# A change to a kernel

A Trainium2 kernel in raw Bass. Each change is traced through the code before it is run; then its result is given, and at the end why.

## The inputs

From the reference program:

~~~python
D_MODEL = 1024
BATCH = 1
SEQ = 256
DEPTH = 2
DEC_BATCH = 8
DEC_SEQ = 1
PAST_LEN = 1024
PAGE_SIZE = 128
HEAD_DIM = 64
DSWA_GROUPS = ((128, 1), (512, 4), (2048, 16))
HEADS_PER_GROUP = 2
A_HEADS = HEADS_PER_GROUP * len(DSWA_GROUPS)
A_WIDTH = A_HEADS * HEAD_DIM
A_OUT = HEADS_PER_GROUP * HEAD_DIM
CONV_WIDTH = 384
CONV_K = 3
C_HEADS = 4
C_DK = 64
C_DV = 64
C_WIDTH = C_HEADS * C_DK
CHUNK = 64
N_BRANCH = 3
D_FF = 4 * D_MODEL
ROPE_THETA = 10000.0
EPS = 1e-6
NEG_BIG = -1e30
LB_FLOOR = 1e-30
IN_COLS = 3 * A_WIDTH + 3 * CONV_WIDTH + 4 * C_WIDTH + N_BRANCH * D_MODEL
kernel_name = 'hybrid_dilated_conv_hgrn2_step'
_drawn_inputs = setup_inputs
def setup_inputs(seed: int = 0) -> dict:
    key = jax.random.key(seed)
    ks = jax.random.split(key, 24)
    d = D_MODEL
    def nrm(k, shape, scale=1.0):
        return jax.random.normal(k, shape, jnp.float32) * scale
    def kv_shape(win):
        return (DEPTH, DEC_BATCH, win, 2, HEADS_PER_GROUP, HEAD_DIM)
    return {
        'x_prompt': nrm(ks[0], (BATCH, SEQ, d)),
        'x_sample': nrm(ks[1], (DEC_BATCH, DEC_SEQ, d)),
        'cache_kv_w128': nrm(ks[2], kv_shape(DSWA_GROUPS[0][0])),
        'cache_kv_w512': nrm(ks[3], kv_shape(DSWA_GROUPS[1][0])),
        'cache_kv_w2048': nrm(ks[4], kv_shape(DSWA_GROUPS[2][0])),
        'state_conv': nrm(ks[5], (DEPTH, DEC_BATCH, CONV_K - 1, CONV_WIDTH)),
        'state_hgrn': nrm(ks[6], (DEPTH, DEC_BATCH, C_HEADS, C_DK, C_DV), 0.3),
        'w_in': nrm(ks[7], (DEPTH, d, IN_COLS), d ** -0.5),
        'b_gate': nrm(ks[8], (DEPTH, N_BRANCH * d), 0.1),
        'norm1': 1.0 + nrm(ks[9], (DEPTH, d), 0.05),
        'conv_w': nrm(ks[10], (DEPTH, CONV_K, CONV_WIDTH), CONV_K ** -0.5),
        'hgrn_lb': nrm(ks[11], (DEPTH, C_WIDTH), 0.5),
        'hgrn_norm': 1.0 + nrm(ks[12], (DEPTH, C_WIDTH), 0.05),
        'w_pa': nrm(ks[13], (DEPTH, A_OUT, d), A_OUT ** -0.5),
        'w_pb': nrm(ks[14], (DEPTH, CONV_WIDTH, d), CONV_WIDTH ** -0.5),
        'w_pc': nrm(ks[15], (DEPTH, C_WIDTH, d), C_WIDTH ** -0.5),
        'w_o': nrm(ks[16], (DEPTH, d, d), d ** -0.5),
        'norm2': 1.0 + nrm(ks[17], (DEPTH, d), 0.05),
        'w_up': nrm(ks[18], (DEPTH, d, D_FF), d ** -0.5),
        'w_down': nrm(ks[19], (DEPTH, D_FF, d), D_FF ** -0.5),
        'norm_f': 1.0 + nrm(ks[20], (d,), 0.05),
    }
def setup_inputs(seed=0):
    import zlib
    import numpy as np
    out = dict(_drawn_inputs(seed))
    spreads = {}
    factors = {'hgrn_norm': 2.861}
    for name, (base, spread) in spreads.items():
        noise = np.random.default_rng([zlib.crc32(name.encode()), seed]).standard_normal(out[name].shape)
        drawn = base * np.exp(spread * noise) if base else spread * noise
        out[name] = __import__('jax').numpy.asarray(drawn.astype(out[name].dtype))
    for name, factor in factors.items():
        out[name] = (out[name] * factor).astype(out[name].dtype)
    return out
~~~

## The kernel

This version passes the check below. Parts that the changes do not touch are left out, as marked.

~~~python
from contextlib import ExitStack
import numpy as np
import concourse.bass as bass
from concourse import mybir
F32 = mybir.dt.float32
F32R = mybir.dt.float32r
U32 = mybir.dt.uint32
ALU = mybir.AluOpType
ACT = mybir.ActivationFunctionType
AX_X = mybir.AxisListType.X
P = 128
D_MODEL, DEPTH, PROMPT, SAMPLES, PAST = 1024, 2, 256, 8, 1024
TOK = PROMPT + SAMPLES
KT = D_MODEL // P
HD = 64
HALF = P // 2
GROUPS = ((128, 1), (512, 4), (2048, 16))
NG = len(GROUPS)
BAND = 128
D_FF = 4 * D_MODEL
FT = D_FF // P
EPS = 1e-6
LB_FLOOR = 1e-30
NEG = -1e30
SCALE = HD ** -0.5
ROW = 2 * 2 * HD
CT_Q, CT_K, CT_V, CT_HB, CT_GB, CT_GC, CT_CQ, CT_CF, CT_CI, CT_CO, CT_GATE = 0, 3, 6, 9, 12, 15, 18, 20, 22, 24, 26
N_GATE = 24
PAIR_ORDER = [10, 9, 11, 12, 0, 1, 2, 3, 4, 5, 6, 7, 8] + list(range(13, 25))
CT_OF_OUT = [2 * c + h for c in PAIR_ORDER for h in range(2)]
OUT_OF_CT = {ct: o for o, ct in enumerate(CT_OF_OUT)}
BRANCHES, BRANCH_GATE = ((1, 3), (4, 2), (0, 1)), (1, 2, 0)
BT = 6
U_IN, U_O, U_UP, U_DN, UNITS = 0, 58, 66, 98, 130
ALONE = 42
UNIT_KINDS = [("in", o) for o in range(ALONE)]
for _i in range(KT // 2):
    UNIT_KINDS += [("in", ALONE + 2 * _i), ("in", ALONE + 2 * _i + 1), ("br", 2 * _i), ("br", 2 * _i + 1)]
UNIT_OF = {kind: u for u, kind in enumerate(UNIT_KINDS)}
O_IN, O_O, O_UP, O_DN, OUTS = 0, 50, 58, 90, 98
RING = 4
PAIRS = UNITS // 2
LEVELS = [1, 2, 4, 8, 16, 32, 64, 128]
TURNS = (
# ... lines 45 to 57 left out
TURN = {name: i for i, name in enumerate(TURNS)}
BANK_TURNS = [len(TURNS[b::4]) for b in range(4)]
OTHER_SIGNAL = {f"branch {m} 2" for m in range(KT)}
READY_TURNS = [sum(name not in OTHER_SIGNAL for name in TURNS[b::4]) for b in range(4)]
READY_INDEX = {name: sum(t not in OTHER_SIGNAL for t in TURNS[i % 4:i + 1:4]) for name, i in TURN.items()}
DVE_STEPS, ACT_STEPS, POOL_STEPS = 23, 1, 68
ZW = 256
C_G1, C_G2, C_BG, C_CW, C_HN, C_LB, C_OM, NPAR = 0, 8, 16, 40, 49, 51, 53, 55
K_ONE, K_ID, K_BLK, K_COS, K_SIN, K_DIAG, K_HSEL = 0, 128, 256, 384, 648, 912, 936
NCONST = 936 + 128
def slot(l, u):
    return (l * UNITS + u) % RING
def bank_of(l, o):
    return (l * OUTS + o) % 4
def trunk(nc, io):
    with ExitStack() as ctx:
        def sb(name, shape, dt=F32, stack=ctx):
            return stack.enter_context(nc.sbuf_tensor(name, shape, dt))
        def sem(name):
            return ctx.enter_context(nc.semaphore(name))
# ... lines 78 to 92 left out
        tok_std = sb("tok_std", [P, 2, 3])
        rstd = sb("rstd", [P, TOK])
# ... lines 95 to 151 left out
        a_full = sb("a_full", [P, RING, TOK])
# ... lines 153 to 157 left out
        ident = consts[:, K_ID:K_ID + P]
        ones = consts[:, K_ONE:K_ONE + P]
# ... lines 160 to 164 left out
        main = [ctx.enter_context(nc.psum_tensor(f"main{i}", [P, 512], F32)) for i in range(4)]
        small = [ctx.enter_context(nc.psum_tensor(f"small{i}", [P, 512], F32)) for i in range(4)]
# ... lines 167 to 170 left out
        piece_landed = [sem(f"piece_landed{i}") for i in range(6)]
# ... lines 172 to 230 left out
        probs_ready = sem("probs_ready")
        probs_t_ready = sem("probs_t_ready")
        s_scored, s_rows_ready, s_exped = sem("s_scored"), sem("s_rows_ready"), sem("s_exped")
        s_probs, s_probs_t = sem("s_probs"), sem("s_probs_t")
        s_att_ready = sem("s_att_ready")
        ya_ready = sem("ya_ready")
        y_hi_ready, y_ready = sem("y_hi_ready"), sem("y_ready")
        gates_ready = sem("gates_ready")
        gated_ready = sem("gated_ready")
        mix_ready, mix_hi_ready, mix_lo_ready = sem("mix_ready"), sem("mix_hi_ready"), sem("mix_lo_ready")
        u_used = sem("u_used")
        a_hi_ready, a_ready = sem("a_hi_ready"), sem("a_ready")
        states_stored = sem("states_stored")
        stored = sem("stored")
        shifted = sem("shifted")
        y_out = sem("y_out")
        x_scaled = sem("x_scaled")
        last_square = sem("last_square")
        waits_over = sem("waits_over")
        def use_bank(pe, l, name):
            i = TURN[name]
            pe.wait_ge(bank_taken[i % 4], l * BANK_TURNS[i % 4] + i // 4 + 1)
            return small[i % 4]
        def done(ins, name):
            ins.then_inc(bank_ready[TURN[name] % 4], 1)
        def take(eng, l, name):
            b = TURN[name] % 4
            eng.wait_ge(bank_ready[b], l * READY_TURNS[b] + READY_INDEX[name])
            return small[b]
        def taken(ins, name):
            ins.then_inc(bank_taken[TURN[name] % 4], 1)
        def after_taken(eng, l, name):
            i = TURN[name]
            eng.wait_ge(bank_taken[i % 4], l * BANK_TURNS[i % 4] + i // 4 + 2)
        def wait_ends(eng):
            eng.sem_inc(waits_over, 1)
        def unit_done(eng, l, u):
            eng.wait_ge(w_used, l * UNITS + 4 + u + 1)
        def z_ready(eng, l, ct):
            eng.wait_ge(out_taken, l * OUTS + 4 + OUT_OF_CT[ct] + 1)
        def x_ready(eng, l, n, m=KT - 1):
            eng.wait_ge(out_taken, l * OUTS + 4 + (0, O_O + m + 1, O_DN + m + 1)[n])
        def stepper(eng, semaphore, l, total):
            count = [0]
            def step(ins):
                count[0] += 1
                ins.then_inc(semaphore, 1)
                eng.wait_ge(semaphore, l * total + count[0])
            def check(fewer=0):
                assert count[0] == total - fewer, (semaphore, count[0])
            return step, check
        def raw_slot(p):
            return (p + 2) % 3 if p < U_UP // 2 else (p - U_UP // 2) % 2
        PIECES = [(0, slice(2 * i, 2 * i + 2)) for i in range(4)] + [(1, slice(4 * i, 4 * i + 4)) for i in range(2)]
        PIECE_DONE = {3: 2, 5: 4}
        def piece_source(i):
            p, ks = PIECES[i]
            first = PAIR_ORDER[p] * 2 * P
            return io["w_in"][bass.ds(0, 1), :, first:first + 2 * P].rearrange("a (k p) n -> p (a k) n", p=P)[:, ks, :]
        def piece_raw(i):
            p, ks = PIECES[i]
            return raw[:, raw_slot(p), ks, :]
        def piece_of(w, i):
            p, ks = PIECES[i]
            return w[:, 2 * p:2 * p + 2, ks, :].rearrange("p u k n -> p k u n")
        def square_of(k):
            return gates[:, 10 + k, :]
        def raw_landings(l, p):
            slots = [raw_slot(q) for q in range(PAIRS)]
            return l * slots.count(raw_slot(p)) + slots[:p + 1].count(raw_slot(p)) - (raw_slot(p) in (raw_slot(0), raw_slot(1)))
        def raw_of(u, k=KT):
            return raw[:, raw_slot(u // 2), 0:k, (u % 2) * P:(u % 2) * P + P]
        STORES, STATE_STORES = 10, 6
        WARM = 12
        SHIFTS = 56
        block = ctx.enter_context(nc.Block())
        @block.sync
        def _(sp):
            for i in range(4):
                ks = slice(i * KT // 4, (i + 1) * KT // 4)
                sp.dma_start(x[:, ks, :], io["xT"].rearrange("(k p) t -> p k t", p=P)[:, ks, :]).then_inc(x_in[i], 16)
            def weights(p, src, first, k=KT):
                if first is not None:
                    sp.wait_ge(w_lo_ready, first)
                    wait_ends(sp)
                sp.dma_start(raw[:, raw_slot(p), 0:k, :], src).then_inc(raw_landed[raw_slot(p)], 16)
            def columns(w, l, first):
                return io[w][bass.ds(l, 1), :, bass.ds(first, 2 * P)].rearrange("a (k p) n -> p (a k) n", p=P)
            def piece(i):
                sp.dma_start(piece_raw(i), piece_source(i)).then_inc(piece_landed[i], 16)
            def pair(l, p):
                first = l * UNITS + 2 * p
                kind, n = UNIT_KINDS[2 * p] if p < U_O // 2 else ("o", 2 * p - U_O)
                if kind == "in":
                    weights(p, columns("w_in", l, PAIR_ORDER[n // 2] * 2 * P), first)
                elif kind == "br":
                    weights(p, columns("w_br", l, n * P), first, k=BT)
                else:
                    weights(p, columns("w_o", l, n * P), first)
            def store(dst, src, signal=stored):
                sp.dma_start(dst, src).then_inc(signal, 16)
            def shift(l, g, b, first, rows):
                win = GROUPS[g][0]
                n = 16 if rows % 16 == 0 else rows
                src = io[f"cache{g}"][bass.ds(l, 1), bass.ds(b, 1), first + 1:first + 1 + rows]
                dst = io[f"kvs{g}"][bass.ds(l, 1), bass.ds(b, 1), first:first + rows]
                assert first + rows <= win - 1
                sp.dma_start(dst.rearrange("l b (n r) c -> (l b n) (r c)", n=n),
                             src.rearrange("l b (n r) c -> (l b n) (r c)", n=n)).then_inc(shifted, 16)
            sp.sem_inc(stored, 16)
            sp.sem_inc(states_stored, 16)
            sp.sem_inc(s_att_ready, 1)
            for l in range(DEPTH):
# ... lines 344 to 346 left out
                for p in range(ALONE // 2):
# ... lines 348 to 369 left out
                    if p == 6:
                        sp.wait_ge(v_out, l * 16 + 16)
                        vs = io["v_scratch"].rearrange("b (hp h v) -> h b hp v", hp=2, h=2)
                        for h in range(2):
                            sp.dma_start(kv_outer[h * HD:(h + 1) * HD, :, :, :],
                                         vs[h].unsqueeze(0).to_broadcast([HD, SAMPLES, 2, HD])).then_inc(v_rows_in, 16)
                    if 5 <= p < 13:
                        shift(l, 1, p - 5, 0, 496)
# ... lines 378 to 422 left out
                    if 17 <= p < 21:
                        for g, (win, dil) in enumerate(GROUPS):
                            n = (win - PROMPT) * ROW // (P * ZW)
                            part = range(n)[(p - 17) * 4:(p - 17) * 4 + 4] if win > PROMPT else ()
                            if part:
                                sp.dma_start(
                                    io[f"kvp{g}"][bass.ds(l, 1), 0, 0:win - PROMPT].rearrange(
                                        "l (p r) c -> (l p) (r c)", p=P).rearrange("p (n c) -> p n c", n=n)[
                                            :, part.start:part.stop, :],
                                    zeros[:, :].unsqueeze(1).to_broadcast([P, len(part), ZW])).then_inc(shifted, 16)
                        shift(l, 0, 2 * (p - 17), 0, 112)
                        shift(l, 0, 2 * (p - 17) + 1, 0, 112)
# ... lines 435 to 440 left out
                    if p == 20:
                        sp.wait_ge(conv_new_ready, l + 1)
                        store(io["convsT"][bass.ds(l, 1)].rearrange("l p j b s -> (l p) (j b s)"),
                              conv_new[:, :, :, :].rearrange("p j b s -> p (j b s)"))
                        store(io["convpT"][bass.ds(l, 1)].rearrange("l p j s -> (l p) j s"),
                              conv_in[:, :, PROMPT:PROMPT + 2])
                for i in range(4):
# ... lines 448 to 458 left out
                    for j in range(2):
                        p = U_UP // 2 + j
                        weights(p, io["w_up"][bass.ds(l, 1), :, bass.ds(i * 512 + j * 2 * P, 2 * P)].rearrange(
                            "a (k p) n -> p (a k) n", p=P), l * UNITS + i * 4 + 2 * p + 2)
                    shift(l, 2, i, 0, 512)
                if l < DEPTH - 1:
                    weights(0, columns("w_in", l + 1, PAIR_ORDER[0] * 2 * P), l * UNITS + U_UP)
                with sp.Fori(0, 4) as i:
                    for kc in range(4):
                        p = U_DN // 2 + kc
                        weights(p, io["w_down"][bass.ds(l, 1), kc * D_MODEL:(kc + 1) * D_MODEL,
                                                   bass.ds(i * 2 * P, 2 * P)].rearrange(
                            "a (k p) n -> p (a k) n", p=P), l * UNITS + i * 8 + 2 * p + 2)
                        if kc < 3:
                            shift(l, 2, i * 2 + kc % 2, 512 + kc // 2 * 512, 512)
            for i in range(4):
                ks = slice(i * KT // 4, (i + 1) * KT // 4)
                sp.wait_ge(y_out, i + 1)
                store(io["yT"].rearrange("(k p) t -> p k t", p=P)[:, ks, :], x[:, ks, :])
            sp.wait_ge(stored, 16 + DEPTH * STORES * 16 + 4 * 16)
            sp.wait_ge(states_stored, 16 + DEPTH * STATE_STORES * 16)
            sp.wait_ge(shifted, DEPTH * SHIFTS * 16)
        @block.tensor
        def _(pe):
            def first_products():
                pe.wait_ge(setup_done, 1)
                for _ in range(WARM):
                    pe.matmul(small[3][:, 0:P], zeros[:, 0:P], zeros[:, 0:P], start=True, stop=True)
            def first_units():
                for i, (p, ks) in enumerate(PIECES):
                    us, ks = (2 * p, 2 * p + 1), range(ks.start, ks.stop)
                    if i == 5:
                        norm1_squares(0)
                    pe.wait_ge(piece_hi, i + 1)
                    for k in ks:
                        pe.wait_ge(h_ready, k + 1)
                        for u in us:
                            pe.matmul(main[u][:, 0:TOK], w_hi[:, u, k, :], h_hi[:, k, :], start=k == 0, stop=False)
                            pe.matmul(main[u][:, 0:TOK], w_hi[:, u, k, :], h_lo[:, k, :], start=False, stop=False)
                    pe.wait_ge(piece_lo, i + 1)
                    for u in us:
                        for k in ks:
                            mm = pe.matmul(main[u][:, 0:TOK], w_lo[:, u, k, :], h_hi[:, k, :], start=False,
                                           stop=k == KT - 1)
                        if k == KT - 1:
                            mm.then_inc(w_used, 1)
            def unit_lo_last(u, out):
                pe.wait_ge(w_hi_ready, u + 1)
                for k in range(KT):
                    pe.matmul(out[:, 0:TOK], w_hi[:, u % RING, k, :], h_hi[:, k, :], start=k == 0, stop=False)
                    pe.matmul(out[:, 0:TOK], w_hi[:, u % RING, k, :], h_lo[:, k, :], start=False, stop=False)
                pe.wait_ge(w_lo_ready, u + 5)
                for k in range(KT):
                    last = pe.matmul(out[:, 0:TOK], w_lo[:, u % RING, k, :], h_hi[:, k, :], start=False,
                                     stop=k == KT - 1)
                return last
            def unit(slot, out, rhs_hi, rhs_lo, k0, nk, wk0=0, start=True, stop=True, per_k=None):
                for k in range(nk):
                    if per_k is not None:
                        per_k(k)
                    wh, wl = w_hi[:, slot, wk0 + k, :], w_lo[:, slot, wk0 + k, :]
                    rh, rl = rhs_hi[:, k0 + k, :], rhs_lo[:, k0 + k, :]
                    pe.matmul(out[:, 0:TOK], wh, rh, start=start and k == 0, stop=False)
                    pe.matmul(out[:, 0:TOK], wh, rl, start=False, stop=False)
                    last = pe.matmul(out[:, 0:TOK], wl, rh, start=False, stop=stop and k == nk - 1)
                return last
            def sum_squares(l, name, n):
                pe.wait_ge(sq_ready, l * 2 + n + 1)
                bank = use_bank(pe, l, name)
                done(pe.matmul(bank[:, 0:TOK], ones, sq_sum[:, :], start=True, stop=True), name)
            def transposes(l, name, parts):
                bank = use_bank(pe, l, name)
                for col, src in parts:
                    k, n = src.shape[0], src.size() // src.shape[0]
                    mm = pe.transpose(bank[0:n, col:col + k], src, ident[0:k, 0:k])
                done(mm, name)
# ... lines 535 to 540 left out
                def operands(hp, h):
                    rows = slice(h * HD, (h + 1) * HD)
                    if i:
                        return k_lv[rows, i % 2, hp, :], q_lv[rows, i % 2, hp, :]
                    return kg[rows, hp, 0:PROMPT], z[rows, CT_CQ + hp, 0:PROMPT]
                def queries(qq, tb):
                    if not i:
                        return qq[:, tb * P:tb * P + P]
                    return qq[:, tb * P:tb * P + P].rearrange("p (n s t) -> p n s t", s=2, t=LEVELS[i - 1])[:, :, 1, :]
# ... lines 550 to 564 left out
            def scores(l, j, gs):
                banks = [use_bank(pe, l, f"scores {h} {j}") for h in range(2)]
                qs, n = (slice(0, P), P) if j == 0 else (slice(P, 2 * P), PROMPT)
                for i, g in enumerate(gs):
                    for h in range(2):
                        rows = slice(h * HD, (h + 1) * HD)
                        mm = pe.matmul(banks[h][:, i * n:(i + 1) * n], z[rows, CT_Q + g, qs], z[rows, CT_K + g, 0:n],
                                       start=True, stop=True)
                        if g == gs[-1]:
                            done(mm, f"scores {h} {j}")
# ... lines 575 to 590 left out
            def norm1_squares(l):
                if l:
                    sum_squares(l, "norm1", 0)
                    return
                pe.wait_ge(ones_set, 1)
                pe.wait_ge(sq_ready, 1)
                bank = use_bank(pe, l, "norm1")
                pe.matmul(bank[:, 0:TOK], ones, sq_sum[:, :], start=True, stop=False)
                pe.wait_ge(late_squares, 1)
                done(pe.matmul(bank[:, 0:TOK], ones, sq[:, :], start=False, stop=True), "norm1")
# ... lines 601 to 722 left out
            for l in range(DEPTH):
                for u, (kind, n) in enumerate(UNIT_KINDS):
# ... lines 725 to 742 left out
                    for j, (k0, nk) in enumerate(BRANCHES):
                        if n == 0:
                            pe.wait_ge(y_ready, l * 3 + j + 1)
                        bank = use_bank(pe, l, f"branch {n} {j}")
                        mm = unit(slot(l, u), bank, y_hi, y_lo, k0, nk, wk0=k0)
                        if j < 2:
                            done(mm, f"branch {n} {j}")
                    mm.then_inc(w_used, 1)
                early = KT - 3
                for ms, k0, nk in (((0, 1), 0, early), ((0, 1), early, KT - early), (range(2, KT), 0, KT)):
                    for m in ms:
# ... lines 754 to 757 left out
                        per_k = (lambda k: pe.wait_ge(mix_lo_ready, l * KT + k0 + k + 1)) if m == 0 else None
                        mm = unit(slot(l, u), main[bank_of(l, O_O + m)], mix_hi, mix_lo, k0, nk, wk0=k0, start=k0 == 0,
                                  stop=k0 + nk == KT, per_k=per_k)
                        if k0 + nk == KT:
                            mm.then_inc(w_used, 1)
                for j in range(4):
                    u = U_UP + j
# ... lines 765 to 777 left out
                with pe.Fori(0, 2) as i:
                    for mp in range(2):
                        for kc in range(4):
                            for h in range(2):
                                n = mp * 8 + kc * 2 + h
                                m = mp * 2 + h
                                pe.wait_ge(w_lo_ready, l * UNITS + i * 16 + U_DN + n + 5)
                                if kc == 0:
                                    pe.wait_ge(out_taken, l * OUTS + i * 4 + O_DN + m + 1)
                                if h == 0:
                                    pe.wait_ge(a_ready, l * FT + kc * KT + KT + 4)
                                unit(slot(l, U_DN + n), main[bank_of(l, O_DN + m)], a_hi, a_lo, kc * KT, KT,
                                     start=kc == 0, stop=kc == 3).then_inc(w_used, 1)
            token_blocks = (0, P, TOK - P)
            pe.wait_ge(sq_ready, DEPTH * 2 + 1)
            bank = use_bank(pe, DEPTH, TURNS[0])
            for b, t in enumerate(token_blocks):
                pe.matmul(bank[:, b:b + 1], sq_sum[:, t:t + P], ones[:, 0:1], start=b == 0, stop=False)
            pe.wait_ge(last_square, 1)
            for b, t in enumerate(token_blocks):
                mm = pe.matmul(bank[:, b:b + 1], rstd[:, t:t + P], ones[:, 0:1], start=False, stop=b == 2)
            done(mm, TURNS[0])
            pe.wait_ge(lb_step, 8)
            bank = use_bank(pe, DEPTH, TURNS[1])
            for b, c, n in ((0, 0, P), (1, 0, P), (2, P - SAMPLES, SAMPLES)):
                mm = pe.matmul(bank[:, b * P:b * P + n], tok_std[:, 1, b:b + 1].to_broadcast([P, P]),
                               ident[:, c:c + n], start=True, stop=True)
            done(mm, TURNS[1])
        @block.scalar
        def _(act):
            def split_hi(l, u, k=KT, need=None, landed=None):
                act.wait_ge(raw_landed[raw_slot(u // 2)], (raw_landings(l, u // 2) if landed is None else landed) * 16)
                act.wait_ge(w_used, l * UNITS + u + 1 if need is None else need)
                act.activation(w_hi[:, slot(l, u), 0:k, :], raw_of(u, k), ACT.Copy).then_inc(w_hi_ready, 1)
            def piece_split_hi(i):
                act.wait_ge(piece_landed[i], 16)
                act.activation(piece_of(w_hi, i), piece_raw(i).rearrange("p k (u n) -> p k u n", u=2), ACT.Copy)\
                   .then_inc(piece_hi, 1)
                if i in PIECE_DONE:
                    act.wait_ge(piece_hi, i + 1)
                    act.sem_inc(w_hi_ready, 2)
            def norm_hi(l, n, k):
                if n == 0:
                    act.wait_ge(x_in[k // 2], 16)
                else:
                    x_ready(act, l, n, k)
                g = (C_G1, C_G2, C_G1)[n]
                act.activation(h_hi[:, k, :], x[:, k, :], ACT.Copy, scale=cur[:, g + k:g + k + 1]).then_inc(h_hi_ready, 1)
            def norm_std(l, n):
                name = ("norm1", "norm2")[n]
                bank = take(act, l, name)
                act.activation(rstd[:, :], bank[:, 0:TOK], ACT.Sqrt, bias=eps[:, 0:1],
                               scale=1.0 / D_MODEL).then_inc(std_ready, 1)
                act.wait_ge(std_ready, l * 2 + n + 1)
                act.sem_inc(bank_taken[TURN[name] % 4], 1)
            def copy_bank(l, name, dst, src_of, signal):
                bank = take(act, l, name)
                act.activation(dst, src_of(bank), ACT.Copy).then_inc(signal, 1)
            def between(l, u, step, freed):
                if u == 2:
# ... lines 838 to 851 left out
                for at, i0, i1, c0, c1 in ((12, 0, 2, 0, 4), (13, 2, 4, 0, 4), (14, 0, 4, 4, 6)):
                    if u == at:
                        z_ready(act, l, CT_Q + c1 - 1)
                        for i in range(i0, i1):
                            own, other = (slice(n * HD // 2, (n + 1) * HD // 2) for n in (i, i ^ 1))
                            act.activation(swapped_qk[own, c0:c1, :], z[other, CT_Q + c0:CT_Q + c1, :], ACT.Copy)\
                               .then_inc(halves_swapped, 1)
# ... lines 859 to 872 left out
                if u == 20:
                    act.wait_ge(stored, l * STORES * 16 + 16)
                    copy_bank(l, "sample q T", q_s[:, :, :].rearrange("p g c -> p (g c)"),
                              lambda b: b[0:SAMPLES, 0:NG * P], q_s_ready)
# ... lines 877 to 896 left out
                if u == 28:
                    act.wait_ge(probs_ready, l + 1)
                    for h in range(2):
                        act.activation(probs[:, h, 0:NG * P], probs[:, h, 0:NG * P], ACT.Copy, scale=stat[:, h, 0:1])
                        ins = act.activation(probs[:, h, NG * P:9 * P], probs[:, h, NG * P:9 * P], ACT.Copy,
                                             scale=stat[:, h, 1:2])
                    ins.then_inc(weighed, 1)
                if u == 29:
                    for hp in range(2):
                        copy = f"head norm {hp}"
                        bank = take(act, l, copy)
                        act.activation(z[:, CT_CI + hp, :], bank[:, 0:TOK], ACT.Sqrt, bias=eps[:, 0:1])\
                           .then_inc(o_std, 1)
# ... lines 910 to 919 left out
                    act.activation(s_rows[:, :], s_rows[:, :], ACT.Exp, bias=s_stat[:, 0:1],
                                   accum_out=s_stat[:, 1:2]).then_inc(s_exped, 1)
                if u == 37:
                    act.wait_ge(yb_ready, l + 1)
                    act.activation(y_hi[:, 1:4, :], z[:, CT_GB:CT_GB + 3, :], ACT.Copy).then_inc(y_hi_ready, 1)
                    act.wait_ge(yc_ready, 2 * l + 2)
                    act.activation(y_hi[:, 4:6, :], o_c[:, :, :], ACT.Copy).then_inc(y_hi_ready, 1)
                if u == 38:
                    copy_bank(l, "sample attend", s_att[:, :], lambda b: b[:, 0:2 * P], s_att_ready)
                    freed("sample attend", s_att_ready, l + 2)
                if u == 41:
                    act.wait_ge(ya_ready, l * 2 + 2)
                    act.activation(y_hi[:, 0, :], y_a[:, :], ACT.Copy).then_inc(y_hi_ready, 1)
            def square(k):
                act.activation(square_of(k), x[:, k, :], ACT.Square).then_inc(squared, 1)
            act.dma_start(piece_raw(0), piece_source(0)).then_inc(piece_landed[0], 16)
            act.dma_start(cur[:, C_G1:C_G1 + KT], io["gain0"]).then_inc(gain_in, 16)
            for i in range(1, 3):
                act.dma_start(piece_raw(i), piece_source(i)).then_inc(piece_landed[i], 16)
            act.wait_ge(setup_done, 1)
            act.activation(std_probe[:, :], eps[:, :], ACT.Sqrt)
            act.wait_ge(gain_in, 16)
            for l in range(DEPTH):
                step, check_steps = stepper(act, act_step, l, ACT_STEPS)
                def freed(name, signal, value):
                    act.wait_ge(signal, value)
                    act.sem_inc(bank_taken[TURN[name] % 4], 1)
                if l == 0:
                    for i in range(4):
                        norm_hi(l, 0, 2 * i)
                        norm_hi(l, 0, 2 * i + 1)
                        piece_split_hi(i)
                    for i in range(4, 6):
# ... lines 953 to 969 left out
                gates_done = 0
                for u, (kind, n) in enumerate(UNIT_KINDS):
                    if u == 8:
                        act.wait_ge(layer_params, l + 1)
# ... lines 974 to 988 left out
                    if kind == "br":
                        act.wait_ge(mix_ready, l * KT + n + 1)
                        act.activation(mix_hi[:, n, :], mix[:, n % 2, :], ACT.Copy).then_inc(mix_hi_ready, 1)
                for m in range(KT):
                    norm_hi(l, 1, m)
                    split_hi(l, U_O + m + 4)
                norm_std(l, 1)
                with act.Fori(0, FT // 4) as i:
                    for j in range(4):
                        act.wait_ge(out_taken, l * OUTS + i * 4 + 4 + O_UP + j + 1)
                        act.wait_ge(a_ready, l * FT + i * 4 + j + 1)
                        act.activation(a_full[:, j, :], u_relu[:, j, :], ACT.Square).then_inc(u_used, 1)
                        act.wait_ge(u_used, l * FT + i * 4 + j + 5)
                        act.activation(a_hi[:, bass.ds(i * 4 + j, 1), :].rearrange("p a t -> p (a t)"),
                                       a_full[:, j, :], ACT.Copy).then_inc(a_hi_ready, 1)
                        v = U_UP + j + 4
                        split_hi(l, v, need=l * UNITS + i * 4 + v + 1,
                                 landed=raw_landings(l, v // 2) + i)
                for u in range(U_DN, UNITS):
                    if u + 4 < UNITS:
                        split_hi(l, u + 4)
                    elif l < DEPTH - 1 and u < UNITS - 1:
                        split_hi(l + 1, u + 4 - UNITS)
                    n = u - U_DN
                    if n % 8 >= 6 and n < FT - 2:
                        norm_hi(l, 2, n // 8 * 2 + n % 2)
                check_steps()
            for k in range(KT):
                x_ready(act, DEPTH - 1, 2, k)
                act.activation((u_relu, a_full)[k // RING][:, k % RING, :], x[:, k, :], ACT.Copy, scale=cur[:, C_G1 + k:C_G1 + k + 1])\
                   .then_inc(x_scaled, 1)
            bank = take(act, DEPTH, TURNS[0])
            act.activation(tok_std[:, 0, :], bank[:, 0:3], ACT.Sqrt, bias=eps[:, 0:1],
                           scale=1.0 / D_MODEL).then_inc(std_ready, 1)
        @block.vector
        def _(dve):
            def split_lo(l, u, k=KT, ready=None):
                dve.wait_ge(w_hi_ready, l * UNITS + u + 1 if ready is None else ready)
                dve.tensor_tensor(w_lo[:, slot(l, u), 0:k, :], raw_of(u, k), w_hi[:, slot(l, u), 0:k, :].bitcast(F32),
                                  ALU.subtract).then_inc(w_lo_ready, 1)
            def piece_split_lo(i):
                dve.wait_ge(piece_hi, i + 1)
                dve.tensor_tensor(piece_of(w_lo, i), piece_raw(i).rearrange("p k (u n) -> p k u n", u=2),
                                  piece_of(w_hi, i).bitcast(F32), ALU.subtract).then_inc(piece_lo, 1)
                if i in PIECE_DONE:
                    dve.wait_ge(piece_lo, i + 1)
                    dve.sem_inc(w_lo_ready, 2)
            def norm_lo(l, n, k):
                g = (C_G1, C_G2, C_G1)[n]
                dve.wait_ge(h_hi_ready, l * 2 * KT + n * KT + k + 1)
                dve.scalar_tensor_tensor(h_lo[:, k, :], x[:, k, :], cur[:, g + k:g + k + 1],
                                         h_hi[:, k, :].bitcast(F32), ALU.mult, ALU.subtract).then_inc(h_ready, 1)
            def last_tile(l):
                dve.wait_ge(w_used, l * UNITS + 4)
                dve.tensor_tensor(x[:, KT - 1, :], main[bank_of(l - 1, OUTS - 1)][:, 0:TOK], x[:, KT - 1, :], ALU.add)\
                   .then_inc(out_taken, 1)
            def evacuate(l, o):
                unit_done(dve, l, UNIT_OF["in", o])
                ct = CT_OF_OUT[o]
                dst = z[:, ct, :] if ct < CT_GATE else gates[:, ct - CT_GATE, :]
                dve.tensor_tensor(dst, main[bank_of(l, o)][:, 0:TOK], rstd[:, :], ALU.mult).then_inc(out_taken, 1)
            dve.sem_inc(w_lo_ready, 4)
            dve.sem_inc(a_ready, 4)
# ... lines 1052 to 1055 left out
            def bounds_max():
                dve.wait_ge(hlb_in, 16)
                dve.tensor_tensor(lb_tmp[:, 0, :], hlb[:, 0, :], hlb[:, 1, :], ALU.max).then_inc(lb_step, 1)
                dve.wait_ge(lb_step, 1)
                for d in range(DEPTH):
                    ins = dve.tensor_tensor(lb_tmp[:, 1 + d, :], hlb[:, d, :], lb_tmp[:, 0, :], ALU.subtract)
                ins.then_inc(lb_ready, 1)
# ... lines 1063 to 1082 left out
            for l in range(DEPTH):
                step, check_steps = stepper(dve, dve_step, l, DVE_STEPS)
                def norm_inverse(n):
                    dve.wait_ge(std_ready, l * 2 + n + 1)
                    step(dve.reciprocal(rstd[:, :], rstd[:, :]))
# ... lines 1088 to 1109 left out
                def mask_scores(j):
                    at, n = ((0, NG * P), (NG * P, 2 * PROMPT), (NG * P + 2 * PROMPT, PROMPT))[j]
                    for h in range(2):
                        name = f"scores {h} {j}"
                        bank = take(dve, l, name)
                        step(dve.scalar_tensor_tensor(probs[:, h, at:at + n], bank[:, 0:n], SCALE, bands[:, at:at + n],
                                                      ALU.mult, ALU.add))
                        dve.sem_inc(bank_taken[TURN[name] % 4], 1)
                def sample_sums(g):
                    dve.wait_ge(s_mult, l * NG + g + 1)
                    n = min(BAND, PAST // GROUPS[g][1])
                    ins = dve.tensor_reduce(sc[0:n, g, :, :],
                                            k_cache[0:n, :, g, :].rearrange("p b (h d) -> p b h d", h=2), AX_X, ALU.add)
                    if n < BAND:
                        ins = dve.memset(sc[n:BAND, g, :, :], NEG / SCALE)
                    return ins
                def new_params():
                    dve.wait_ge(params_in, 16)
                    dve.wait_ge(h_ready, l * 2 * KT + KT)
                    step(dve.tensor_copy(cur[:, :], par[:, bass.ds(l, 1), :].rearrange("p a c -> p (a c)")))
                    dve.sem_inc(layer_params, 1)
                def late_square(k, number):
                    dve.wait_ge(squared, number)
                    if k == KT - 3:
                        return step(dve.tensor_tensor(sq[:, :], square_of(KT // 2), square_of(k), ALU.add))
                    ins = dve.tensor_tensor(sq[:, :], sq[:, :], square_of(k), ALU.add)
                    if k == KT - 1:
                        ins.then_inc(late_squares, 1)
                    else:
                        step(ins)
# ... lines 1140 to 1157 left out
                for at, (kind, u) in enumerate(UNIT_KINDS):
# ... lines 1159 to 1215 left out
                    if u == 22:
                        dve.wait_ge(bands_in, 16)
                        dve.wait_ge(k_tm_ready, l + 1)
                        mask_scores(0)
                        dve.reduce_max(stat[:, :, 0:1], probs[:, :, 0:NG * P], AX_X, negate=True).then_inc(maxed, 1)
                    if u == 23:
                        mask_scores(1)
                    if u == 24:
                        mask_scores(2)
                        dve.reduce_max(stat[:, :, 1:2], probs[:, :, NG * P:9 * P], AX_X, negate=True).then_inc(maxed, 1)
                    if u == 25:
                        bank = take(dve, l, "sample recurrence")
# ... lines 1228 to 1248 left out
                    if u == 32:
# ... lines 1250 to 1255 left out
                        step(dve.reduce_sum(s_rows[:, NG * P:NG * P + NG], new_sc[:, :, :], AX_X))
                        dve.reduce_max(s_stat[:, 0:1], s_rows[:, :], AX_X, negate=True).then_inc(s_rows_ready, 1)
                    if u == 34:
                        dve.wait_ge(s_exped, l + 1)
# ... lines 1260 to 1324 left out
                with dve.Fori(0, FT // 4) as i:
                    for j in range(4):
                        dve.wait_ge(w_used, l * UNITS + i * 4 + 4 + U_UP + j + 1)
                        dve.wait_ge(u_used, l * FT + i * 4 + j + 1)
                        dve.scalar_tensor_tensor(u_relu[:, j, :], main[bank_of(l, O_UP + j)][:, 0:TOK], 0.0, rstd[:, :],
                                                 ALU.max, ALU.mult).then_inc(out_taken, 1)
                        v = U_UP + j + 3
                        split_lo(l, v, ready=l * UNITS + i * 4 + v + 1)
                        dve.wait_ge(a_hi_ready, l * FT + i * 4 + j + 1)
                        at = bass.ds(i * 4 + j, 1)
                        dve.tensor_tensor(a_lo[:, at, :].rearrange("p a t -> p (a t)"), a_full[:, j, :],
                                          a_hi[:, at, :].rearrange("p a t -> p (a t)").bitcast(F32),
                                          ALU.subtract).then_inc(a_ready, 1)
# ... lines 1338 to 1342 left out
                        m = n // 8 * 2 + n % 2
                        unit_done(dve, l, u)
                        dve.tensor_tensor(x[:, m, :], main[bank_of(l, O_DN + m)][:, 0:TOK], x[:, m, :], ALU.add)\
                           .then_inc(out_taken, 1)
                    if u + 3 < UNITS:
                        split_lo(l, u + 3)
                    elif l < DEPTH - 1:
                        split_lo(l + 1, u + 3 - UNITS)
                check_steps(0 if l == 0 else 2)
            last_tile(DEPTH)
            dve.wait_ge(out_taken, DEPTH * OUTS + 4)
            dve.tensor_tensor(rstd[:, :], x[:, KT - 1, :], x[:, KT - 1, :], ALU.mult).then_inc(last_square, 1)
            dve.wait_ge(std_ready, DEPTH * 2 + 1)
            dve.reciprocal(tok_std[:, 1, :], tok_std[:, 0, :]).then_inc(lb_step, 1)
            bank = take(dve, DEPTH, TURNS[1])
            for k in range(0, KT, 2):
                dve.wait_ge(x_scaled, k + 2)
                dve.tensor_tensor(x[:, k:k + 2, :], (u_relu, a_full)[k // RING][:, k % RING:k % RING + 2, :],
                                  bank[:, 0:TOK].unsqueeze(1).to_broadcast([P, 2, TOK]), ALU.mult).then_inc(y_out, 1)
        @block.gpsimd
        def _(pool):
            def squares(step, norm, ready, previous, n=KT):
                for k in range(n):
                    ready(k)
                    if k == 0:
                        previous()
                        step(pool.tensor_tensor(sq_sum[:, :], x[:, k, :], x[:, k, :], ALU.mult))
                        continue
                    step(pool.tensor_tensor(sq[:, :], x[:, k, :], x[:, k, :], ALU.mult))
                    ins = pool.tensor_tensor(sq_sum[:, :], sq_sum[:, :], sq[:, :], ALU.add)
                    if k < n - 1:
                        step(ins)
                ins.then_inc(sq_ready, 1)
            def clear_early():
                pool.memset(att[:, :, :, :].rearrange("p a b c -> p (a b c)"), 0.0).then_inc(att_clear, 1)
                pool.memset(q_heads[:, :, :, :].rearrange("p a b c -> p (a b c)"), 0.0)
                pool.memset(k_lv[:, :, :, :].rearrange("p a h t -> p (a h t)"), 0.0)
            pool_start, _ = stepper(pool, pool_setup, 0, 0)
            clear_early()
            pool.memset(ones, 1.0).then_inc(ones_set, 1)
            for k in range(4):
                pool.wait_ge(x_in[k // 2], 16)
# ... lines 1385 to 1390 left out
            for l in range(DEPTH):
# ... lines 1392 to 1398 left out
                z_ready(pool, l, CT_CQ + 1)
                for i, half in enumerate(LEVELS, 1):
                    if i >= 3:
                        take(pool, l, f"level {i - 2} 1")
                    def halves(t, s, half=half):
                        return t.rearrange("p h (n s t) -> p h n s t", s=2, t=half)[:, :, :, s, :]
# ... lines 1405 to 1435 left out
                for i in range(2):
                    pool.wait_ge(q_rows_in[i], l * 16 + 16)
                for g, (win, dil) in enumerate(GROUPS):
                    n = min(BAND, PAST // dil)
                    pool.tensor_tensor(k_cache[0:n, :, g, :], k_cache[0:n, :, g, :], q_rows[0:n, :, g, :], ALU.mult)\
# ... lines 1441 to 1443 left out
                z_ready(pool, l, CT_GC + 2)
                pool.wait_ge(stored, l * STORES * 16 + 16)
                pool.tensor_tensor(conv_in[:, :, 2:2 + PROMPT], z[:, CT_HB:CT_HB + 3, 0:PROMPT],
                                   z[:, CT_GC:CT_GC + 3, 0:PROMPT], ALU.mult)
# ... lines 1448 to 1453 left out
                for tap in (2, 1, 0):
                    w = cur[:, C_CW + tap * 3:C_CW + tap * 3 + 3].unsqueeze(2)
                    to = acc if tap == 2 else part
                    pool.tensor_tensor(to[:, :, 0:PROMPT], conv_in[:, :, tap:tap + PROMPT],
                                       w.to_broadcast([P, 3, PROMPT]), ALU.mult)
                    step(pool.tensor_tensor(to[:, :, PROMPT:TOK], conv_u[:, :, :] if tap == 2 else conv_s[:, :, :, tap],
                                            w.to_broadcast([P, 3, SAMPLES]), ALU.mult))
                    if tap < 2:
                        step(pool.tensor_tensor(acc, acc, part, ALU.add))
# ... lines 1463 to 1466 left out
                def mix_half(m):
                    pool.wait_ge(mix_hi_ready, l * KT + m + 1)
                    pool.tensor_tensor(mix_lo[:, m, :], mix[:, m % 2, :], mix_hi[:, m, :].bitcast(F32),
                                       ALU.subtract).then_inc(mix_lo_ready, 1)
                for m in range(KT - 1):
                    for j in range(3):
                        after_taken(pool, l, f"branch {m} {j}")
                    if m >= 2:
                        pool.wait_ge(mix_lo_ready, l * KT + m - 1)
                    s = m % 2
                    step(pool.tensor_tensor(gated[:, s, 0, :], gated[:, s, 0, :], gated[:, s, 1, :], ALU.add))
                    pool.tensor_tensor(mix[:, s, :], gated[:, s, 0, :], gated[:, s, 2, :], ALU.add).then_inc(mix_ready, 1)
                    if m:
                        mix_half(m - 1)
                mix_half(KT - 2)
                squares(step, 1, lambda m: x_ready(pool, l, 1, m), lambda: take(pool, l, "norm1"))
                squares(step, 2, lambda m: x_ready(pool, l, 2, m), lambda: take(pool, l, "norm2"),
                        KT - 1 if l == DEPTH - 1 else KT)
                check_steps(2 if l == DEPTH - 1 else 0)
def constants():
    c = np.zeros((P, NCONST), np.float32)
    c[:, K_ID:K_ID + P] = np.eye(P)
    c[:, K_ONE:K_ONE + P] = 1.0
    for head in range(2):
        r = slice(head * HD, (head + 1) * HD)
        c[r, K_BLK + head * HD:K_BLK + (head + 1) * HD] = 1.0 / HD
    half = HD // 2
    inv = (np.float32(10000.0) ** (-np.arange(half, dtype=np.float32) / np.float32(half))).astype(np.float32)
    pos = np.concatenate([np.arange(PROMPT), np.full(SAMPLES, PAST)]).astype(np.float32)
    ang = inv[np.arange(P) % half][:, None] * pos[None, :]
    c[:, K_COS:K_COS + TOK] = np.cos(ang.astype(np.float32))
    sign = np.where(np.arange(P) % HD < half, -1.0, 1.0)[:, None]
    c[:, K_SIN:K_SIN + TOK] = np.sin(ang.astype(np.float32)) * sign
    for b in range(SAMPLES):
        for h in range(2):
            for g in range(NG):
                c[b * 2 + h, K_DIAG + g * SAMPLES + b] = 1.0
            c[b * 2 + h, K_HSEL + h * HD:K_HSEL + (h + 1) * HD] = 1.0
    return c
def band_masks():
    out = []
    for q0, n in ((0, P), (P, PROMPT)):
        for win, dil in GROUPS:
            q = q0 + np.arange(P)[:, None]
            k = np.arange(n)[None, :]
            ok = (k <= q) & ((q - k) % dil == 0) & (q - k <= win)
            out.append(np.where(ok, 0.0, NEG))
    return np.concatenate(out, 1).astype(np.float32)
def level_masks():
    s, t = np.arange(P)[:, None], np.arange(P)[None, :]
    out = [s == t]
    for half in LEVELS[:-1]:
        late = (t[0] % (2 * half) >= half).nonzero()[0]
        out.append(((s // (2 * half) == t // (2 * half)) & (s % (2 * half) < half))[:, late])
    return np.concatenate(out, 1).astype(np.float32)
def kernel(x_prompt, x_sample, cache_kv_w128, cache_kv_w512, cache_kv_w2048, state_conv, state_hgrn,
# ... lines 1523 to 1525 left out
    A = np.ascontiguousarray
    def columns(a):
        a = np.asarray(a)
        return a.reshape(DEPTH, -1, P).transpose(2, 0, 1)
# ... lines 1530 to 1553 left out
    io = {n: nc.dram_tensor(f"in_{n}", a.shape, mybir.dt.from_np(a.dtype), kind="ExternalInput").ap()
          for n, a in arrays.items()}
    io |= {n: nc.dram_tensor(f"out_{n}", s, F32, kind="ExternalOutput").ap() for n, s in outs.items()}
    io["v_scratch"] = nc.dram_tensor("v_scratch", (SAMPLES, 2 * P), F32, kind="Internal").ap()
    io["q_scratch"] = nc.dram_tensor("q_scratch", (SAMPLES, NG * P), F32, kind="Internal").ap()
# ... lines 1559 to 1568 left out
~~~

## The check

Each version is built for the chip and then run in the instruction-level simulator with its race detector on. The run must end, and the outputs must be finite and agree with the reference within bounds. A version can fail by a data race, a semaphore race, a deadlock, NaN or inf, wrong values, a read of memory that it has not written, or a refusal by the build. The simulator fills memory that was never written with NaN and refuses most reads of bytes that still belong to an earlier tile.

## Change 1, to the kernel above

~~~diff
--- before.py
+++ after.py
@@ -243,7 +243,8 @@
         states_stored = sem("states_stored")
         stored = sem("stored")
         shifted = sem("shifted")
-        y_out = sem("y_out")
+        y_out, y_out_pool = sem("y_out"), sem("y_out_pool")
+        inverse_copied = sem("inverse_copied")
         x_scaled = sem("x_scaled")
         last_square = sem("last_square")
         waits_over = sem("waits_over")
@@ -300,6 +301,9 @@
             return l * slots.count(raw_slot(p)) + slots[:p + 1].count(raw_slot(p)) - (raw_slot(p) in (raw_slot(0), raw_slot(1)))
         def raw_of(u, k=KT):
             return raw[:, raw_slot(u // 2), 0:k, (u % 2) * P:(u % 2) * P + P]
+        def store_y(eng, i):
+            ks = slice(i * KT // 4, (i + 1) * KT // 4)
+            eng.dma_start(io["yT"].rearrange("(k p) t -> p k t", p=P)[:, ks, :], x[:, ks, :]).then_inc(stored, 16)
         STORES, STATE_STORES = 10, 6
         WARM = 12
         SHIFTS = 56
@@ -471,10 +475,9 @@
                             "a (k p) n -> p (a k) n", p=P), l * UNITS + i * 8 + 2 * p + 2)
                         if kc < 3:
                             shift(l, 2, i * 2 + kc % 2, 512 + kc // 2 * 512, 512)
-            for i in range(4):
-                ks = slice(i * KT // 4, (i + 1) * KT // 4)
+            for i in (0, 2):
                 sp.wait_ge(y_out, i + 1)
-                store(io["yT"].rearrange("(k p) t -> p k t", p=P)[:, ks, :], x[:, ks, :])
+                store_y(sp, i)
             sp.wait_ge(stored, 16 + DEPTH * STORES * 16 + 4 * 16)
             sp.wait_ge(states_stored, 16 + DEPTH * STATE_STORES * 16)
             sp.wait_ge(shifted, DEPTH * SHIFTS * 16)
@@ -794,14 +797,18 @@
             for b, t in enumerate(token_blocks):
                 pe.matmul(bank[:, b:b + 1], sq_sum[:, t:t + P], ones[:, 0:1], start=b == 0, stop=False)
             pe.wait_ge(last_square, 1)
-            for b, t in enumerate(token_blocks):
-                mm = pe.matmul(bank[:, b:b + 1], rstd[:, t:t + P], ones[:, 0:1], start=False, stop=b == 2)
+            rows = slice(P - 32, P)
+            pe.matmul(bank[rows, 2:3], rstd[:, TOK - 32:TOK], ones[:, 0:1], start=False, stop=False)
+            for b in range(2):
+                mm = pe.matmul(bank[:, b:b + 1], rstd[:, b * P:b * P + P], ones[:, 0:1], start=False, stop=b == 1)
             done(mm, TURNS[0])
             pe.wait_ge(lb_step, 8)
             bank = use_bank(pe, DEPTH, TURNS[1])
-            for b, c, n in ((0, 0, P), (1, 0, P), (2, P - SAMPLES, SAMPLES)):
-                mm = pe.matmul(bank[:, b * P:b * P + n], tok_std[:, 1, b:b + 1].to_broadcast([P, P]),
-                               ident[:, c:c + n], start=True, stop=True)
+            for b in range(2):
+                pe.matmul(bank[:, b * P:b * P + P], tok_std[:, 1, b:b + 1].to_broadcast([P, P]), ident,
+                          start=True, stop=True)
+            mm = pe.matmul(bank[:, 2 * P:TOK], tok_std[rows, 1, 2:3].to_broadcast([32, P]),
+                           ident[rows, P - SAMPLES:P], start=True, stop=True)
             done(mm, TURNS[1])
         @block.scalar
         def _(act):
@@ -932,9 +939,8 @@
                     act.activation(y_hi[:, 0, :], y_a[:, :], ACT.Copy).then_inc(y_hi_ready, 1)
             def square(k):
                 act.activation(square_of(k), x[:, k, :], ACT.Square).then_inc(squared, 1)
-            act.dma_start(piece_raw(0), piece_source(0)).then_inc(piece_landed[0], 16)
             act.dma_start(cur[:, C_G1:C_G1 + KT], io["gain0"]).then_inc(gain_in, 16)
-            for i in range(1, 3):
+            for i in range(3):
                 act.dma_start(piece_raw(i), piece_source(i)).then_inc(piece_landed[i], 16)
             act.wait_ge(setup_done, 1)
             act.activation(std_probe[:, :], eps[:, :], ACT.Sqrt)
@@ -1020,6 +1026,11 @@
             bank = take(act, DEPTH, TURNS[0])
             act.activation(tok_std[:, 0, :], bank[:, 0:3], ACT.Sqrt, bias=eps[:, 0:1],
                            scale=1.0 / D_MODEL).then_inc(std_ready, 1)
+            bank = take(act, DEPTH, TURNS[1])
+            act.activation(rstd[:, :], bank[:, 0:TOK], ACT.Copy).then_inc(inverse_copied, 1)
+            for i in (1, 3):
+                act.wait_ge((y_out, y_out_pool)[i // 3], (2, 1)[i // 3])
+                store_y(act, i)
         @block.vector
         def _(dve):
             def split_lo(l, u, k=KT, ready=None):
@@ -1355,7 +1366,7 @@
             dve.wait_ge(std_ready, DEPTH * 2 + 1)
             dve.reciprocal(tok_std[:, 1, :], tok_std[:, 0, :]).then_inc(lb_step, 1)
             bank = take(dve, DEPTH, TURNS[1])
-            for k in range(0, KT, 2):
+            for k in range(0, KT - 2, 2):
                 dve.wait_ge(x_scaled, k + 2)
                 dve.tensor_tensor(x[:, k:k + 2, :], (u_relu, a_full)[k // RING][:, k % RING:k % RING + 2, :],
                                   bank[:, 0:TOK].unsqueeze(1).to_broadcast([P, 2, TOK]), ALU.mult).then_inc(y_out, 1)
@@ -1483,6 +1494,10 @@
                 squares(step, 2, lambda m: x_ready(pool, l, 2, m), lambda: take(pool, l, "norm2"),
                         KT - 1 if l == DEPTH - 1 else KT)
                 check_steps(2 if l == DEPTH - 1 else 0)
+            pool.wait_ge(inverse_copied, 1)
+            pool.wait_ge(x_scaled, KT)
+            pool.tensor_tensor(x[:, KT - 2:KT, :], a_full[:, RING - 2:RING, :],
+                               rstd[:, :].unsqueeze(1).to_broadcast([P, 2, TOK]), ALU.mult).then_inc(y_out_pool, 1)
 def constants():
     c = np.zeros((P, NCONST), np.float32)
     c[:, K_ID:K_ID + P] = np.eye(P)
~~~

### Trace

1. The hunks, in order.
 - Semaphores: `y_out_pool` and `inverse_copied` are added.
 - `store_y(eng, i)` stores x tiles 2i and 2i+1 to `yT`, adding 16 to `stored`.
 - Sync: stores only i = 0 and 2, waiting for `y_out` 1 and 3. The closing wait on `stored` is unchanged.
 - Tensor: in the TURNS[0] bank, the third block of the late square shrinks to `bank[rows, 2:3]` with rows 96..127, issued first. In the TURNS[1] bank, the sample columns 256..263 now come from a product with K = 32.
 - Scalar start: the `gain0` load now precedes all three pieces.
 - Scalar end: takes TURNS[1], copies the bank into `rstd`, and stores i = 1 and 3.
 - Vector: the final loop ends at k = 4.
 - Gpsimd: a final product writes `x[:, 6:8, :]`.

2. Late squares, indices. `token_blocks` is (0, 128, 136), so block 2 holds token 136 + p at partition p. The new stationary operand `rstd[:, TOK - 32:TOK]` is tokens 232..263, and 232 − 136 = 96, so it lands on partitions 96..127. The sample tokens 256..263 sit at partitions 120..127, inside the slice. Rows 0..95 of column 2 keep the sum without tile 7. They are written, finite and non-negative, so the square root and reciprocal stay finite. Those rows are not used later (step 4).

3. Late squares, accumulation bits. The first product has `start=b == 0` with M = 128, which clears the bits of the bank in all four quadrants. Columns 1 and 2 then overwrite and set their bits. The M = 32 product with `start=False` adds in quadrant 3, column 2. Columns 0 and 1 get their additions afterwards. The Trainium skill's PSUM page says the last flag has no effect on the chip, so moving `stop` to b == 1 changes no value. That closing product also spans all four quadrants. Output start partition 96 with 32 columns is among the column tiles the skill lists, 0/32/64/96.

4. Sample product. `tok_std[rows, 1, 2:3].to_broadcast([32, P])` and `ident[rows, P - SAMPLES:P]` both start at partition 96, with K = 32, M = 128, N = 8. The identity has ones at row 120 + n, column 120 + n, so output column 256 + n receives the inverse at partition 120 + n, token 256 + n. The value is right on every output row. Its `start=True` clears bits, not the data of columns 0..255. Could the row tile collide with the preceding products in this bank? Those have K = 128 and occupy rows 96..127 too, so they are not separate, disjoint row tiles. The page's measured case concerns different row tiles of one tiling mode; this mixed case is not stated there. The `lb_step` wait of 8 remains in front.

5. Scalar start. `gain_in` and `piece_landed[0..2]` are separate semaphores, each waited for at 16. The destinations `cur` and `raw` do not overlap, so the reorder changes timing only.

6. Overwriting `rstd`. Does the copy arrive while PE still reads the late square? Vector writes it with `last_square`, PE waits `pe.wait_ge(last_square, 1)`, and TURNS[1] becomes ready after PE has finished those products, since products complete in program order. Scalar's `take(act, DEPTH, TURNS[1])` follows that, so the write is ordered after both the vector write and the PE reads.

7. Gpsimd product. It waits `inverse_copied` ≥ 1 and `x_scaled` ≥ 8. For k = 6 and 7, `(u_relu, a_full)[k // RING]` selects `a_full` at k % 4 = 2 and 3, exactly `a_full[:, RING - 2:RING, :]`. All operands are SBUF, which suits an engine without PSUM access. Vector's earlier read of x tile 7 produced `last_square`, which precedes the copy through PE. Scalar's reads of tiles 6 and 7 are counted in `x_scaled`. The writes to x are ordered.

8. Stores. Vector now runs k = 0, 2, 4 and raises `y_out` to 1, 2, 3. Sync stores at 1 and 3. Scalar evaluates i = 1 as `y_out` ≥ 2 and i = 3 as `y_out_pool` ≥ 1. Four stores still add 64 to `stored`, and the last wait, 16 + 320 + 64 = 400, needs them all from both queues. An order between the two queues is not required. No reachable value is exceeded, so no deadlock appears here.

9. Who reads the TURNS[1] bank? TURN 1 is `small[1]`. Vector has `bank = take(dve, DEPTH, TURNS[1])` and reads `bank[:, 0:TOK]` in each of three products. Scalar now has `bank = take(act, DEPTH, TURNS[1])` and reads the same `bank[:, 0:TOK]`. Both waits carry the same value on `bank_ready[1]`, so both pass on the one `done(mm, TURNS[1])`.

10. Does another wait separate the two? Vector's waits are `x_scaled` ≥ 2, 4, 6. Scalar issues all eight scalings before its TURNS[0] take, so those counts are already met or nearly so. Scalar's copy waits for no `y_out`, and vector waits for no `inverse_copied`. `std_ready` and `lb_step` lie earlier in the chain. Nothing orders the copy against the three products, and both start on the same signal.

11. Is a pair of reads harmless? Both read identical, finished bytes, so no value depends on order in an ordinary memory. The Trainium skill's PSUM page says otherwise for this memory: two different engines in one bank and quadrant at once raise a collision, ScalarE reading beside VectorE reading included, and colliding reads mostly return wrong data. All 128 partitions are read by both, so every quadrant overlaps. In the printed final phase before the change, vector alone reads this bank.

12. Weighing. Shapes, sums, accumulation bits, store counts and SBUF ordering close. The one open place is `small[1]`, read by scalar's copy and vector's products with no order between them, on practically every schedule. The forecast is a PSUM bank conflict. The reservation is that a detector looking only for pairs with a write would let this through.

Verdict before the run: it fails with a data race (chance of passing: 46 in 100).

### Result

The version failed with a data race.

~~~text
PsumBankConflict: PSUM bank conflict (core 0): DVE READ(small1) and the earlier Activation READ(small1) both use PSUM bank 5, partitions 0-31, and nothing orders them: the earlier instruction is Activation instruction #605 and engine DVE is only synchronized with Activation instructions through #604.
Prior Instruction I-7495 : ACT Activation wait:S[bank_ready1]>=35 out=[dt.float32@rstd_set:[[264, 128], [1, 264]]] in=[dt.float32@small1_set:[[512, 128], [1, 264]], 0, 1, 0] func=ActivationFunctionType.Copy  update:S[inverse_copied]++1
Current Instruction I-9023 : DVE TensorTensor wait:S[x_scaled]>=2 out=[dt.float32@x_set:[[2112, 128], [1, 528]]] in=[dt.float32@u_relu_set:[[1056, 128], [1, 528]], dt.float32@small1_set:[[512, 128], [0, 2], [1, 264]]] op=AluOpType.mult  update:S[y_out]++1
~~~

## Trying a fix

Steps 9 to 11 found it: Activation #605 copies `small1` and signals `inverse_copied`, while DVE I-9023, synchronized only through #604, reads bank 5. A repair can order the reads; DVE waiting for `inverse_copied` before its loop does so and keeps the copy early for gpsimd.

~~~diff
--- before.py
+++ after.py
@@ -1367,4 +1367,5 @@
             dve.reciprocal(tok_std[:, 1, :], tok_std[:, 0, :]).then_inc(lb_step, 1)
             bank = take(dve, DEPTH, TURNS[1])
+            dve.wait_ge(inverse_copied, 1)
             for k in range(0, KT - 2, 2):
                 dve.wait_ge(x_scaled, k + 2)
~~~

All three vector products now follow the only scalar read of `small1`. No cycle arises: the copy needs TURNS[1], whose products need `lb_step` 8, which vector raises before the new wait, and the copy waits for no `y_out`. No count changes, since `inverse_copied` rises once and both waiters ask for 1. The remaining risk is a second fault later in the gpsimd product or the two-queue stores, where the printed waits seem complete. A pass is likely. Chance of passing: 90 in 100.

The patched version passed the check.

The pass confirms the added wait before vector's loop and, with it, the Pool product and the stores on two queues; the patched version was not run on a chip. It cures the fault: the two engines' reads can no longer overlap, and what it gives up is vector's start beside the copy. "the only scalar read of `small1`" holds for this last turn alone: earlier turns reuse the bank, and `TURNS` is left out. With the same wait, vector could read `rstd` instead.

## Why change 1 failed

The rule comes from the message and from the Trainium skill's PSUM page, which agree: accesses by two engines to one bank and quadrant need an order, two reads included. Before the change, vector was the only printed reader of this bank in the final phase, so `take` alone was enough.

A chip would be harmed if the reads overlap: the page measured ScalarE-read with VectorE-read raising `PSUM_COLLISION` and mostly returning wrong data. This kernel on a chip: not run.

The trace in hindsight. The forecast was right. Steps 9 to 11 decided it, and they hold. Recounted: 136 + 96 = 232, 16 + 320 + 64 = 400, and `a_full` indices 2 and 3 for k = 6 and 7.

The result settles step 12's reservation: the checker does flag two reads. The patched version keeps the K = 32 product and the `rows` slice, so step 4's mixed row-tile doubt met no objection in the simulator, though that settles nothing about a chip. It also keeps the copy into `rstd`, Pool's product and the split stores, so its pass bears out the ordering and counts of steps 6 to 8 under the race detector. No deciding step rested on left-out lines.

To carry over. When a change gives a second engine its own read of a PSUM bank after one shared ready signal, look for an order between the two readers, because reads by two engines in the same bank and quadrant conflict when nothing orders them.
